# A change to a kernel

A Trainium2 kernel in Tile. Each change is traced through the code before it is run; then its result is given, and at the end why.

## The inputs

From the reference program:

~~~python
D_MODEL = 1024
BATCH = 1
SEQ = 512
DEPTH = 2
N_MIXERS = 2
N_CONV_LAYERS = (DEPTH + 1) // 2
N_MLA_LAYERS = DEPTH // 2
N_DENSE_LAYERS = (DEPTH + 1) // 2
N_MOE_LAYERS = DEPTH // 2
CONV_WIDTH = 3
N_HEADS = 8
QK_NOPE_DIM = 128
QK_ROPE_DIM = 64
QK_HEAD_DIM = QK_NOPE_DIM + QK_ROPE_DIM
V_HEAD_DIM = 128
Q_LORA_RANK = 384
KV_LORA_RANK = 256
ROPE_THETA = 10000.0
Q_BLOCK = 128
D_FF_DENSE = 2816
N_EXPERTS = 8
TOP_K = 2
D_FF_EXPERT = 2048
EPS = 1e-6
kernel_name = "hybrid_shortconv_mla_moe_trunk"
_drawn_inputs = setup_inputs
def setup_inputs(seed: int = 0) -> dict:
    key = jax.random.key(seed)
    ks = jax.random.split(key, 24)
    f32 = jnp.float32
    res_scale = (2 * DEPTH) ** -0.5
    def w(k, shape, fan_in, extra=1.0):
        return jax.random.normal(k, shape, f32) * (fan_in ** -0.5) * extra
    def gain(k, shape):
        return 1.0 + 0.02 * jax.random.normal(k, shape, f32)
    x = jax.random.normal(ks[0], (BATCH, SEQ, D_MODEL), f32)
    start = jax.random.randint(ks[1], (BATCH, 1), 0, 4096, dtype=jnp.int32)
    positions = (start + jnp.arange(SEQ, dtype=jnp.int32)[None, :]).astype(jnp.int32)
    return {
        "x": x,
        "positions": positions,
        "norm_mix": gain(ks[2], (DEPTH, D_MODEL)),
        "norm_ffn": gain(ks[3], (DEPTH, D_MODEL)),
        "conv_w_in": w(ks[4], (N_CONV_LAYERS, D_MODEL, 3 * D_MODEL), D_MODEL),
        "conv_w": w(ks[5], (N_CONV_LAYERS, CONV_WIDTH, D_MODEL), CONV_WIDTH),
        "conv_w_out": w(ks[6], (N_CONV_LAYERS, D_MODEL, D_MODEL), D_MODEL, res_scale),
        "mla_w_down": w(ks[7], (N_MLA_LAYERS, D_MODEL, Q_LORA_RANK + KV_LORA_RANK + QK_ROPE_DIM), D_MODEL),
        "mla_q_a_norm": gain(ks[8], (N_MLA_LAYERS, Q_LORA_RANK)),
        "mla_kv_a_norm": gain(ks[9], (N_MLA_LAYERS, KV_LORA_RANK)),
        "mla_w_uq": w(ks[10], (N_MLA_LAYERS, Q_LORA_RANK, N_HEADS * QK_HEAD_DIM), Q_LORA_RANK),
        "mla_w_ukv": w(ks[11], (N_MLA_LAYERS, KV_LORA_RANK, N_HEADS * (QK_NOPE_DIM + V_HEAD_DIM)), KV_LORA_RANK),
        "mla_q_norm": gain(ks[12], (N_MLA_LAYERS, QK_HEAD_DIM)),
        "mla_k_norm": gain(ks[13], (N_MLA_LAYERS, QK_HEAD_DIM)),
        "mla_w_o": w(ks[14], (N_MLA_LAYERS, N_HEADS * V_HEAD_DIM, D_MODEL), N_HEADS * V_HEAD_DIM, res_scale),
        "ffn_w_gate": w(ks[15], (N_DENSE_LAYERS, D_MODEL, D_FF_DENSE), D_MODEL),
        "ffn_w_up": w(ks[16], (N_DENSE_LAYERS, D_MODEL, D_FF_DENSE), D_MODEL),
        "ffn_w_down": w(ks[17], (N_DENSE_LAYERS, D_FF_DENSE, D_MODEL), D_FF_DENSE, res_scale),
        "moe_router": w(ks[18], (N_MOE_LAYERS, D_MODEL, N_EXPERTS), D_MODEL),
        "moe_w_gate": w(ks[19], (N_MOE_LAYERS, N_EXPERTS, D_MODEL, D_FF_EXPERT), D_MODEL),
        "moe_w_up": w(ks[20], (N_MOE_LAYERS, N_EXPERTS, D_MODEL, D_FF_EXPERT), D_MODEL),
        "moe_w_down": w(ks[21], (N_MOE_LAYERS, N_EXPERTS, D_FF_EXPERT, D_MODEL), D_FF_EXPERT, res_scale),
    }
def setup_inputs(seed=0):
    import zlib
    import numpy as np
    out = dict(_drawn_inputs(seed))
    spreads = {}
    factors = {'norm_ffn': 2.747,
     'mla_q_a_norm': 8.0,
     'mla_kv_a_norm': 7.525,
     'mla_q_norm': 8.0,
     'mla_k_norm': 8.0}
    for name, (base, spread) in spreads.items():
        noise = np.random.default_rng([zlib.crc32(name.encode()), seed]).standard_normal(out[name].shape)
        drawn = base * np.exp(spread * noise) if base else spread * noise
        out[name] = __import__('jax').numpy.asarray(drawn.astype(out[name].dtype))
    for name, factor in factors.items():
        out[name] = (out[name] * factor).astype(out[name].dtype)
    return out
~~~

## The kernel

This version passes the check below. Parts that the changes do not touch are left out, as marked.

~~~python
import math
from contextlib import ExitStack
from functools import partial
from itertools import chain
import concourse.bass as bass
import concourse.tile as tile
from concourse import mybir
from concourse.bass import ds
from concourse._compat import with_exitstack
F32 = mybir.dt.float32
F32R = mybir.dt.float32r
BF16 = mybir.dt.bfloat16
# ... lines 13 to 18 left out
P = 128
T = 512
D = 1024
NB = D // P
# ... lines 23 to 25 left out
NE = 8
# ... lines 27 to 45 left out
class Stream:
# ... lines 47 to 55 left out
    def load(self, parts=None):
        src, w, _, wt = self.chunks[self.n_raw]
        pool, n = self.ring.pop(0)
        self.ring.append((pool, n))
        t = pool.tile([P, wt], F32, name="w_raw", tag="w_raw", bufs=n)
# ... lines 61 to 70 left out
    def split_hi(self):
        k = self.n_split
        _, w, lo_dt, wt = self.chunks[k]
# ... lines 74 to 77 left out
    def split_lo(self):
        k = self.n_lo
        _, w, lo_dt, wt = self.chunks[k]
# ... lines 81 to 84 left out
    def split(self, parts=None, lag=False):
# ... lines 86 to 91 left out
        _, w, lo_dt, wt = self.chunks[k]
# ... lines 93 to 118 left out
    def block(self):
        if self.j == TW:
            self.chunk()
            self.j = 0
        s = slice(self.j * P, (self.j + 1) * P)
        self.j += 1
        return self.hi[self.k][:, s], self.lo[self.k][:, s]
class Blocks:
    def __init__(self, tiles):
        self.tiles = tiles
# ... lines 129 to 131 left out
def hybrid_trunk_kernel(ctx, tc, xT_in, pos_in, vecs_in, rope_g, invf_in, ident_in, cst_in, info_in, dslot_in,
                        tab_init, w_a, w_hp, w_o, router_in, w_moe, out):
    nc = tc.nc
    mm = nc.tensor.matmul
# ... lines 136 to 154 left out
    xT = right(xtctx, "xtpool").tile([P, NB, T], F32, name="xT")
    xpool = right(xctx, "xpool")
    ws = Stream(nc, right(wctx, "rpool"), right(wctx, "wpool"), chunks, 1, 2)
    ws.limit = n_dense
    ws.raw_limit = n_dense
# ... lines 160 to 162 left out
    for kb in range(NB):
# ... lines 164 to 183 left out
    rhl = cpool.tile([P, NB, 2 * NE], F32R, name="rhl")
    def constants(pool):
# ... lines 186 to 190 left out
        rt = pool.tile([P, NB, NE], F32, name="rt", bufs=1)
# ... lines 192 to 200 left out
        tt(rt, rt, vec[:, V_FFN1:V_FFN1 + NB][:, :, None].to_broadcast([P, NB, NE]), ALU.mult)
# ... lines 202 to 218 left out
    def rows3(pss, n, xh, xl, xb=None):
        at = [(ps, kc) for ps in pss for kc in range(n)]
        while at:
            m = min(len(at), TW - ws.j % TW)
            part, at = at[:m], at[m:]
            w = [ws.block() for _ in part]
            if xb is None:
                for (ps, kc), (wh, wl) in zip(part, w):
                    mm(ps, wh, xh[:, kc, :], start=kc == 0, stop=False)
                    mm(ps, wh, xl[:, kc, :], start=False, stop=False)
                    mm(ps, wl, xh[:, kc, :], start=False, stop=kc == n - 1)
                continue
            for (ps, kc), (wh, _) in zip(part, w):
                mm(ps, wh, xh[:, kc, :], start=kc == 0, stop=False)
                mm(ps, wh, xl[:, kc, :], start=False, stop=False)
            for (ps, kc), (_, wl) in zip(part, w):
                mm(ps, wl, xb[:, kc, :], start=False, stop=kc == n - 1)
# ... lines 236 to 255 left out
    def split_x(xs, kb, g, pool, xb=None):
        xh, xl, acc = xs
# ... lines 258 to 262 left out
    def tok_sums(ps, acc):
        for tb in range(TB):
            mm(ps[:, tb:tb + 1], acc[:, tb * P:(tb + 1) * P], ones[:, 0:1], start=True, stop=True)
    rctx = ExitStack()
    rope_pool = rctx.enter_context(tc.tile_pool(name="rope", bufs=1))
    with tc.tile_pool(name="dn", bufs=1) as dn, tc.tile_pool(name="dt", bufs=2) as dt, \
            tc.tile_pool(name="dps", bufs=8, space=PSUM) as dps:
        def psum():
            return dps.tile([P, T], F32, name="ps", tag="ps")
        def norm_bcast(acc):
            ps = psum()
            mm(ps, ones, acc, start=True, stop=True)
# ... lines 275 to 283 left out
        ps = psum()
        for i in range(10):
            mm(ps, warm[:, 0:P], warm, start=i == 0, stop=i == 9)
        xs = new_xs()
        xb = dn.tile([P, NB, T], BF16, name="xb")
        rows0 = [psum() for _ in range(3)]
        first = chain(ws.split(parts[0]), ws.split(parts[1]))
        ws.manual = True
        for kb in range(NB):
# ... lines 293 to 295 left out
            split_x(xs, kb, V_MIX0, dt, xb)
            w = [ws.block() for _ in rows0]
            for ps, (wh, _) in zip(rows0, w):
                mm(ps, wh, xs[0][:, kb, :], start=kb == 0, stop=False)
                mm(ps, wh, xs[1][:, kb, :], start=False, stop=False)
            for ps, (_, wl) in zip(rows0, w):
                mm(ps, wl, xb[:, kb, :], start=False, stop=kb == NB - 1)
        list(first)
        ws.manual = False
# ... lines 305 to 311 left out
        for i in range(NB):
            pc, pu, pb = rows0 if i == 0 else [psum() for _ in range(3)]
            if i:
                rows3([pc, pu, pb], NB, xs[0], xs[1], xb)
            if i == 0:
                r = norm_bcast(xs[2])
# ... lines 318 to 336 left out
        xs = new_xs()
        xb = dn.tile([P, NB, T], BF16, name="xb")
        for fos in PAIRS:
            rows = [psum() for _ in fos]
            rows3(rows, NB, gh, gl, gb)
            for fo, ps in zip(fos, rows):
                tt(xT[:, fo, :], ps, xT[:, fo, :], ALU.add)
                split_x(xs, fo, V_FFN0, dt, xb)
        for half in range(2):
# ... lines 346 to 348 left out
            for f in range(11):
                pg, pu = psum(), psum()
                rows3([pg, pu], NB, xs[0], xs[1], xb)
                if half == 0 and f == 0:
                    r = norm_bcast(xs[2])
                g = dt.tile([P, T], F32, name="t1")
                tt(g, pg, r, ALU.mult)
                act(g, g, AF.Silu)
                u = dt.tile([P, T], F32, name="t2")
                tt(u, pu, r, ALU.mult)
                tt(u, u, g, ALU.mult)
                nc.scalar.copy(ah[:, f, :], u)
                tt(al[:, f, :], u, ah[:, f, :].bitcast(F32), ALU.subtract)
                nc.scalar.copy(ab[:, f, :], u)
            if half == 1:
                xs = new_xs()
            for fos in PAIRS:
                rows = [psum() for _ in fos]
                rows3(rows, 11, ah, al, ab)
                for fo, ps in zip(fos, rows):
                    tt(xT[:, fo, :], ps, xT[:, fo, :], ALU.add)
                    if half == 1:
                        split_x(xs, fo, V_MIX1, dt)
    man = ExitStack()
    man.enter_context(tc.manual_schedule())
    ws.manual = True
    list(ws.load())
    mctx = ExitStack()
    mp = mctx.enter_context(tc.tile_pool(name="mp", bufs=1))
    mps = mctx.enter_context(tc.tile_pool(name="mps", bufs=8, space=PSUM))
    mt = mctx.enter_context(tc.tile_pool(name="mt", bufs=2))
    m1ctx = ExitStack()
    m1 = m1ctx.enter_context(tc.tile_pool(name="m1", bufs=1))
    def psum():
        return mps.tile([P, T], F32, name="ps", tag="ps")
    def small(shape, name, bufs=2):
        return spool.tile([P] + shape, F32, name=name, tag=f"s_{name}", bufs=bufs)
    def bc(ap, shape):
        return ap[:, :, None].to_broadcast(shape)
    def split_ps(hi, lo, ps, g=None):
        if g is None:
            return [lambda: nc.scalar.copy(hi, ps), lambda: tt(lo, ps, hi.bitcast(F32), ALU.subtract)]
        return [lambda: act(hi, ps, AF.Copy, scale=g),
                lambda: stt(lo, ps, g, hi.bitcast(F32), op0=ALU.mult, op1=ALU.subtract)]
    def split_next(n=4):
        k = ws.n_split
        w = ws.chunks[k][1]
        ws.hi[k], ws.lo[k] = [ws.pool.tile([P, CW], dt, name=t, tag=t, bufs=2)
                              for t, dt in (("w_hi", F32R), ("w_lo", ws.chunks[k][2]))]
        ws.n_split += 1
        ws.n_lo += 1
        def step(i):
            c = slice(i * w // n, (i + 1) * w // n)
            hi, raw = ws.hi[k][:, c], ws.raw[k][:, c]
            nc.scalar.copy(hi, raw)
            def low():
                tt(ws.lo[k][:, c], raw, hi.bitcast(F32), ALU.subtract)
                if i == n - 1:
                    del ws.raw[k]
                    if ws.n_raw < ws.raw_limit:
                        list(ws.load())
            return [low]
        return [partial(step, i) for i in range(n)]
    slot, due = [0], []
    def emit(*items):
        now = []
        for f in items:
            for n, stage in enumerate(f() or ()):
                now.append((slot[0] + 1 + n, stage))
        ready = [x for x in due if x[0] <= slot[0]]
        due[:] = [x for x in due if x[0] > slot[0]] + now
        for _, stage in sorted(ready, key=lambda x: x[0]):
            stage()
        slot[0] += 1
    ch = mp.tile([P, 5, T], F32R, name="ch")
    cl = mp.tile([P, 5, T], F32R, name="cl")
    acc_q = m1.tile([P, T], F32, name="acc_q")
    m = cpool.tile([P, 12], F32, name="m12")
    rs = cpool.tile([P, 12], F32, name="rs12")
    r1sq = cpool.tile([P, 4], F32, name="r1sq")
    ssr = cpool.tile([P, 4], F32, name="ssr")
    sc2 = cpool.tile([P, 8], F32, name="sc2")
    r1, s_cq, s_ckv = rs[:, 0:4], rs[:, 4:8], rs[:, 8:12]
    def down_mm():
# ... lines 433 to 440 stand in the diff
        def high():
            act(ch[:, i, :], ps, AF.Copy, scale=col(g))
            act(sq, ps, AF.Square)
        def low():
            stt(cl[:, i, :], ps, col(g), ch[:, i, :].bitcast(F32), op0=ALU.mult, op1=ALU.subtract)
            if sq is not acc:
                tt(acc, acc, sq, ALU.add)
        return [high, low]
    def token_scale(c, acc, n):
        ps = psum()
        tok_sums(ps[:, 0:4], acc)
        mc = m[:, c:c + 4]
        if c:
            tt(mc, ps[:, 0:4], r1sq, ALU.mult)
            ts(mc, mc, 1.0 / n, EPS, op0=ALU.mult, op1=ALU.add)
        else:
            ts(mc, ps[:, 0:4], 1.0 / n, EPS, op0=ALU.mult, op1=ALU.add)
        rsqrt_s(rs[:, c:c + 4], mc)
        if c:
            tt(rs[:, c:c + 4], rs[:, c:c + 4], r1, ALU.mult)
        else:
            tt(r1sq, r1, r1, ALU.mult)
    def rope(dst, src, nh, which, t0=0, nt=TB, tt=tt):
        t = [tables[:, which, i, t0:t0 + nt, None, :].to_broadcast([P, nt, nh, 32]) for i in range(4)]
        a = mt.tile([P, 4, 32], F32, name="ra", bufs=1).rearrange("p (t h) d -> p t h d", h=nh)
        b = mt.tile([P, 4, 32], F32, name="rb2", bufs=1).rearrange("p (t h) d -> p t h d", h=nh)
        x1, x2 = src[:, :, :, 0:32], src[:, :, :, 32:64]
        tt(a, x1, t[0], ALU.mult)
        tt(b, x2, t[1], ALU.mult)
        tt(dst[:, :, :, 0:32], a, b, ALU.subtract)
        tt(a, x2, t[2], ALU.mult)
        tt(b, x1, t[3], ALU.mult)
        tt(dst[:, :, :, 32:64], a, b, ALU.add)
    b8 = [P, TB, 2]
    class Pair:
        def __init__(s, hp):
            s.hp = hp
            s.n_h, s.n_o = (0, 1, 2, 4)[hp], (3, 5, 6, 7)[hp]
            s.qT, s.kT, s.qr, s.kr, s.p = {}, {}, {}, {}, {}
        def begin(s):
            s.q_sb = mp.tile([P, TB, 2, 192], F32, name="q_sb")
            s.k_sb = mp.tile([P, TB, 2, P], F32, name="k_sb")
            s.v = [mt.tile([P, TB, 2, P], F32R, name=n) for n in ("vh", "vl")]
            s.ssq, s.ssk = small([TB, 2], "ssq"), small([TB, 2], "ssk")
        def arenas(s):
            s.o = [t[:, 2 * (s.hp % 2):2 * (s.hp % 2) + 2, :] for t in o_ar]
            s.qr = [t[:, 0, :] for t in qk_ar]
            s.kr = [[t[:, 1, :], t[:, 2, :]] for t in qk_ar]
            s.qTl = [t[:, 3, :] for t in qk_ar]
        def kv(s, tb):
            wh, wl = ws.hi[NA + s.n_h], ws.lo[NA + s.n_h]
            t_s = slice(tb * P, (tb + 1) * P)
            ps = psum()
            for kc in range(2):
                w_s = slice(1152 + kc * 512, 1152 + (kc + 1) * 512)
                mm(ps, ch[:, 3 + kc, t_s], wh[:, w_s], start=kc == 0, stop=False)
                mm(ps, ch[:, 3 + kc, t_s], wl[:, w_s], start=False, stop=False)
                mm(ps, cl[:, 3 + kc, t_s], wh[:, w_s], start=False, stop=kc == 1)
            pv = ps.rearrange("p (h k d) -> p h k d", h=2, k=2)
            hi, lo = split_ps(s.v[0][:, tb], s.v[1][:, tb], pv[:, :, 1, :], s_ckv[:, tb:tb + 1])
            def high():
                nc.scalar.copy(s.k_sb[:, tb], pv[:, :, 0, :])
                for h in range(2):
                    junk = mt.tile([P, 192], F32, name="junk", bufs=1)
                    act(junk[:, 0:P], pv[:, h, 0, :], AF.Square, accum_out=s.ssk[:, tb, h:h + 1])
                hi()
            return [high, lo]
        def q(s, tb):
            wh, wl = ws.hi[NA + s.n_h], ws.lo[NA + s.n_h]
            t_s = slice(tb * P, (tb + 1) * P)
            ps = psum()[:, 0:384]
            for kc in range(3):
                w_s = slice(kc * 384, (kc + 1) * 384)
                mm(ps, ch[:, kc, t_s], wh[:, w_s], start=kc == 0, stop=False)
                mm(ps, ch[:, kc, t_s], wl[:, w_s], start=False, stop=False)
                mm(ps, cl[:, kc, t_s], wh[:, w_s], start=False, stop=kc == 2)
            def copy():
                nc.scalar.copy(s.q_sb[:, tb], ps.rearrange("p (h d) -> p h d", h=2))
                for h in range(2):
# ... lines 520 to 522 left out
        def k_scales(s):
# ... lines 524 to 536 left out
        def k_scaled(s):
            for h in range(2):
                tt(s.k_sb[:, :, h, :], s.k_sb[:, :, h, :], s.a_k[:, :, h:h + 1].to_broadcast([P, TB, P]), ALU.mult)
        def q_rope(s, i):
# ... lines 541 to 544 left out
        def q_scales(s):
# ... lines 546 to 552 left out
        def transposed(s, dst, src, g=None):
            ps = psum()
            for tb in range(TB):
                nc.tensor.transpose(ps[:, tb * P:(tb + 1) * P], src(tb), ident)
            return split_ps(dst[0], dst[1], ps, g)
        def tr_kr(s, h):
            return s.transposed(s.kr[h], lambda tb: s.krh[:, tb, h].rearrange("p u d -> p (u d)"))
        def tr_qr(s):
            ps = psum()
            for tb in range(TB):
                nc.tensor.transpose(ps[:, tb * P:(tb + 1) * P], s.qro[:, tb], ident)
            own = [slice(64 * h, 64 * h + 64) for h in range(2)]
            def high():
                for h in range(2):
                    nc.scalar.copy(s.qr[h][own[h], :], ps[own[h], :])
            def low():
                for h in range(2):
                    tt(s.qr[h][own[1 - h], :], ps[own[h], :], s.qr[h][own[h], :].bitcast(F32), ALU.subtract)
            return [high, low]
        def tr_k(s, h):
            s.kT[h] = [mt.tile([P, T], F32R, name=n) for n in ("kTh", "kTl")]
            return s.transposed(s.kT[h], lambda tb: s.k_sb[:, tb, h, :], col(V_KN))
        def tr_q(s, h):
            s.qT[h] = [mt.tile([P, T], F32R, name="qTh"), s.qTl[h]]
            return s.transposed(s.qT[h], lambda tb: s.q_sb[:, tb, h, 0:P], col(V_QN))
        def scores(s, h, qb):
            n = (qb + 1) * P
            q_s = slice(qb * P, n)
            ps = psum()
            i = 0
            for a, b in ((0, 0), (0, 1), (1, 0)):
                mm(ps[:, 0:n], s.qT[h][a][:, q_s], s.kT[h][b][:, 0:n], start=i == 0, stop=False)
                i += 1
            for k in s.kr[h]:
                mm(ps[:, 0:n], s.qr[h][:, q_s], k[:, 0:n], start=False, stop=False)
            mm(ps[:, q_s], ident_b, mask_b, start=False, stop=True)
            sc = ps[:, 0:n]
            mx, rsum = small([1], "mx", 4), small([1], "rsum", 4)
            sq_ap = s.s_q[:, qb, h:h + 1]
            p = s.p[h, qb] = mt.tile([P, T], F32, name="p", bufs=4)[:, 0:n]
            def high():
                nc.vector.tensor_reduce(mx, sc, axis=AX.X, op=ALU.max)
                ts(mx, mx, sq_ap, -1.0, op0=ALU.mult, op1=ALU.mult)
            def exp():
                act(p, sc, AF.Exp, bias=mx, scale=sq_ap, accum_out=rsum)
            def scale():
                nc.vector.reciprocal(rsum, rsum)
                ts(p, p, rsum, None, op0=ALU.mult)
            return [high, exp, scale]
        def probs(s, h, qb):
            p = s.p.pop((h, qb))
            if qb == 0:
                s.pt = [mp.tile([P, TB, T], F32R, name=n) for n in ("pth", "ptl")]
            n = (qb + 1) * P
            q_s = slice(qb * P, n)
            pt = psum()
            for kb in range(qb + 1):
                nc.tensor.transpose(pt[:, kb * P:(kb + 1) * P], p[:, kb * P:(kb + 1) * P], ident)
            hi, lo = [t[:, 0:qb + 1, q_s] for t in s.pt]
            return split_ps(hi, lo, pt[:, 0:n].rearrange("p (k q) -> p k q", q=P))
        def values(s, h):
            ps = psum()
            vh, vl = s.v
            for kb in range(TB):
                k_s = slice(kb * P, T)
                mm(ps[:, k_s], vh[:, kb, h, :], s.pt[0][:, kb, k_s], start=kb == 0, stop=False)
                mm(ps[:, k_s], vh[:, kb, h, :], s.pt[1][:, kb, k_s], start=False, stop=False)
                mm(ps[:, k_s], vl[:, kb, h, :], s.pt[0][:, kb, k_s], start=False, stop=kb == TB - 1)
            return split_ps(s.o[0][:, h, :], s.o[1][:, h, :], ps)
        def out_mm(s, ps, fo):
            wh, wl = ws.hi[NA + s.n_o], ws.lo[NA + s.n_o]
            for h in range(2):
                b_s = slice((2 * fo + h) * P, (2 * fo + h + 1) * P)
                mm(ps, wh[:, b_s], s.o[0][:, h, :], start=h == 0, stop=False)
                mm(ps, wh[:, b_s], s.o[1][:, h, :], start=False, stop=False)
                mm(ps, wl[:, b_s], s.o[0][:, h, :], start=False, stop=h == 1)
        def out_row(s, fo):
            ps = psum()
            s.out_mm(ps, fo)
            return [lambda: tt(xT[:, fo, :], ps, xT[:, fo, :], ALU.add)]
    pairs = [Pair(hp) for hp in range(4)]
    p0, p1 = pairs[0:2]
# ... lines 635 to 642 stand in the diff
        for tb in range(TB):
            nc.tensor.transpose(pst[:, tb * 64:(tb + 1) * 64], kr_raw[0:64, tb * P:(tb + 1) * P], ident[0:64, 0:64])
        def copy():
            nc.vector.tensor_copy(kr_t, pst[:, 0:256].rearrange("p (t d) -> p t d", t=TB))
        def rest():
            rope(kr, kr_t[:, :, None, :], 1, 1)
            for tb in range(TB):
                junk = mt.tile([P, 192], F32, name="junk", bufs=1)
                act(junk[:, 0:64], kr_t[:, tb, :], AF.Square, accum_out=ssr[:, tb:tb + 1])
            tt(ssr, ssr, r1sq, ALU.mult)
        return [copy, rest]
    def kv_scale():
        token_scale(8, acc_kv, 256)
        tt(sc2[:, 4:8], s_ckv, s_ckv, ALU.mult)
    def q_scale():
        token_scale(4, acc_q, 384)
        tt(sc2[:, 0:4], s_cq, s_cq, ALU.mult)
    kr_raw = mt.tile([P, T], F32, name="kr_raw", tag="p", bufs=4)
    kr_t = m1.tile([P, TB, 64], F32, name="kr_t")
# ... lines 662 to 702 stand in the diff
                  W=(4, 6, 7, 8, 17, 21, 22, 24))] * 2,
           dict(n=16, S=(0, 1, 2, 3, 8, 9, 10, 11), T=(4, 5, 6, 7, 12, 13, 14, 15), V=11, W=(3, 5, 7, 9))]
    def later(f, *args):
        return lambda: [partial(f, *args)]
    def plan(hp):
        cur, nxt, prv, y = pairs[hp], pairs[hp + 1] if hp < 3 else None, pairs[hp - 1] if hp else None, lay[hp]
        f = [[] for _ in range(y["n"])]
        def put(i, *fs):
            f[i].extend(fs)
        if prv:
            put(2, partial(prv.values, 1))
            put(0 if nxt else 3, *tr(cur, "k1", "q1"))
            put(1 if nxt else 4, *tr(cur, "kr1"))
        put(y["V"], partial(cur.values, 0))
        for i, (n_s, n_t) in enumerate(zip(y["S"], y["T"])):
            put(n_t, partial(cur.probs, *divmod(i, TB)))
# ... lines 719 to 732 stand in the diff
            put(1, nxt.begin, kv[hp + 1][0])
            put(3, kv[hp + 1][1])
            put(4, kv[hp + 1][2])
            put(5, kv[hp + 1][3])
            put(6, later(nxt.k_scales))
            put(7, q[hp + 1][0])
            put(8, q[hp + 1][1])
            put(10, q[hp + 1][2])
            put(10, later(nxt.k_scaled))
            put(11, q[hp + 1][3])
            put(9, later(nxt.q_rope, 0))
            put(12, later(nxt.q_rope, 1))
            put(13, *tr(nxt, "k0"))
            put(14, *tr(nxt, "kr0"))
            put(17, *tr(nxt, "q0"))
            put(21, later(nxt.q_scales))
            put(23, *tr(nxt, "qr"))
            for i, fo in zip((12, 15, 18, 19, 21, 22, 25, 26), o):
                put(i, fo)
        else:
            for i, fo in zip((5, 6, 7, 9, 13, 14), o):
                put(i, fo)
        return f
    todo = []
    for hp in range(4):
        for i, fs in enumerate(plan(hp)):
            if i in lay[hp]["W"]:
                todo = todo or split_next()
                fs = fs + [todo.pop(0)]
            emit(*fs)
    emit(partial(pairs[2].out_row, 6))
    emit(partial(pairs[2].out_row, 7))
    emit()
    emit(partial(pairs[3].values, 1))
    while due:
        emit()
    acc = xpool.tile([P, T], F32, name="acc")
    mctx.close()
    rctx.close()
    mraw = ctx.enter_context(tc.tile_pool(name="mraw", bufs=1, reuse_waits="tile"))
    wmoe = ctx.enter_context(tc.tile_pool(name="wmoe", bufs=1, reuse_waits="tile"))
    fp = ctx.enter_context(tc.tile_pool(name="fp", bufs=2, reuse_waits="tile"))
    octx, pctx = ExitStack(), ExitStack()
    ot = octx.enter_context(tc.tile_pool(name="ot", bufs=2, reuse_waits="tile"))
    lps = pctx.enter_context(tc.tile_pool(name="lps", bufs=1, space=PSUM, reuse_waits="tile"))
    ops = pctx.enter_context(tc.tile_pool(name="ops", bufs=6, space=PSUM, reuse_waits="tile"))
    plt = lps.tile([P, T], F32, name="plt")
    misc = lps.tile([P, T], F32, name="misc")
    pl = misc[:, 0:64].rearrange("p (t k e) -> p t k e", t=TB, k=2)
    pss = misc[:, 64:64 + TB]
    pc = misc[:, 72:112].rearrange("p (t e) -> p t e", e=NE)
    ws.k, ws.ring, ws.raw_limit = n_dense - 1, [(mraw, 5)] * 5, len(chunks)
    for _ in range(5):
        list(ws.load())
    split = {}
    def logits(fo):
        xh, xl = split.pop(fo)
        mm(plt[0:2 * NE, :], rhl[:, fo, :], xh, start=fo == 0, stop=False)
        mm(plt[0:NE, :], rhl[:, fo, 0:NE], xl, start=False, stop=fo == NB - 1)
    ws.pool, ws.ahead, ws.limit, ws.manual = wmoe, 2, len(chunks), True
    pieces = ws.split([256] * 8, True)
    for fo in range(NB):
        ps = ops.tile([P, T], F32, name="ps", tag="ps")
        pairs[3].out_mm(ps, fo)
        if fo >= 2:
            logits(fo - 2)
        tt(xT[:, fo, :], ps, xT[:, fo, :], ALU.add)
        xh = ot.tile([P, T], F32R, name="xhr", bufs=3)
        xl = ot.tile([P, T], F32R, name="xlr", bufs=3)
        nc.scalar.copy(xh, xT[:, fo, :])
        if fo > 0:
            pxh, pxl = split[fo - 1]
            tt(pxl, xT[:, fo - 1, :], pxh.bitcast(F32), ALU.subtract)
        split[fo] = xh, xl
        sq = acc if fo == 0 else ot.tile([P, T], F32, name="sq", tag="sq")
        act(sq, xT[:, fo, :], AF.Square)
        if 0 < fo < NB - 1:
            nc.gpsimd.tensor_tensor(acc, acc, sq, ALU.add)
        if fo < NB - 1:
            next(pieces)
    tt(xl, xT[:, NB - 1, :], xh.bitcast(F32), ALU.subtract)
# ... lines 814 to 816 left out
    tr = [[None, quarter(part, 1)] for part in "hl"]
    hps = []
    def rows_mm(i, ps=None):
        hf, tb = divmod(i, TB)
        ps = ps or ops.tile([P, T], F32, name="ps", tag="ps")
# ... lines 822 to 824 left out
    def rows_ev(i):
        hf, tb = divmod(i, TB)
        hi, lo = tr[0][hf][:, tb, :], tr[1][hf][:, tb, :]
# ... lines 828 to 830 left out
        hf, tb = divmod(i, TB)
# ... lines 832 to 836 left out
    logits(NB - 2)
    logits(NB - 1)
# ... lines 839 to 847 left out
    for tb in range(TB):
        nc.tensor.transpose(misc[:, tb * 2 * NE:(tb + 1) * 2 * NE], lgt[:, tb * P:(tb + 1) * P],
                            ident[0:2 * NE, 0:2 * NE])
    for tb in range(TB):
        t_s = slice(tb * P, (tb + 1) * P)
        mm(pss[:, tb:tb + 1], acc[:, t_s], ones[:, 0:1], start=tb == 0, stop=tb == TB - 1)
    rows_mm(5)
    idle = lps.tile([P, T], F32, name="plt")
    def keep_warm(n):
        for _ in range(n):
            mm(idle, ones_b, ones_b[:, None, :].to_broadcast([P, TB, P]), start=True, stop=True)
# ... lines 859 to 863 left out
    class Expert:
# ... lines 865 to 873 left out
        def find(s, e):
            ps = tps.tile([P, T], F32, name="tp", tag="tp")[:, 0:16].rearrange("p (k h i) -> p k h i", k=2, h=2)
            for k, c in enumerate((0, 3 + 3 * e)):
                for hf in range(s.nh):
                    for tb in range(TB):
                        mm(ps[0:s.hc, k, hf, 0:3], s.oh[:, tb, hf * s.hc:(hf + 1) * s.hc], info[:, tb, c:c + 3],
# ... lines 880 to 902 left out
        def load_mm(s, g):
            if g == 0:
                s.hold()
            f0, f1 = g, g + 1 if g < LOADS - 1 else NB
# ... lines 907 to 912 left out
        def load_ev(s, g):
            f0, f1 = g, g + 1 if g < LOADS - 1 else NB
# ... lines 915 to 920 left out
        def hidden_mm(s, f):
# ... lines 922 to 926 left out
            for w, x, n in ((hi, s.xe, 2 * s.cap), (lo, s.xb, s.cap)):
                for i in range(2):
                    for kc in range(NB):
                        b = (i * NB + kc) * P
                        mm(s.ps[:, i, 0:n], w[:, b:b + P], x[:, kc], start=w is hi and kc == 0,
                           stop=w is lo and kc == NB - 1)
# ... lines 933 to 947 left out
        def down_mm(s, k):
            hi, lo = s.chunk()
            kq = k % 4
            if s.nh == 1:
                if kq == 0:
                    s.dp = gps.tile([P, 2, T], F32, name="gu", tag="gu")[0:s.cap, 0]
                for j in range(4):
                    for part in range(2):
                        mm(s.dp, s.ae[:, 4 * kq + j, part, :], hi[:, j * T:(j + 1) * T],
                           start=kq + j + part == 0, stop=False)
                for j in range(4):
                    mm(s.dp, s.ab[:, 4 * kq + j, :], lo[:, j * T:(j + 1) * T], start=False, stop=kq + j == 6)
                return
            if kq == 0:
                s.dp = [gps.tile([P, 2, T], F32, name="gu", tag="gu") for _ in range(2)]
            for qs in ((0, 1), (2, 3)) if kq == 3 else ((0, 1, 2, 3),):
                for w, x, n in ((hi, s.ae, 2 * s.cap), (lo, s.ab, s.cap)):
                    for q in qs:
                        for j in range(4):
                            b = j * T + q * P
                            mm(s.dp[q // 2][:, q % 2, 0:n], w[:, b:b + P], x[:, 4 * kq + j],
                               start=w is hi and kq + j == 0, stop=w is lo and kq + j == 6)
        def down_add(s, half):
            if half == 0:
                if s.nh == 1:
                    s.yt = late[0].tile([P, 2, D], F32, name="yt", bufs=1)
                else:
                    s.y = late[0].tile([P, NB, CAP], F32, name="y")[:, :, 0:s.cap]
# ... lines 976 to 998 left out
    ws.grow(ctx.enter_context(tc.tile_pool(name="mraw2", bufs=1, reuse_waits="tile")), 1)
# ... lines 1000 to 1010 left out
    for part in range(2):
        tr[part][0] = quarter("hl"[part], 0)
# ... lines 1013 to 1018 left out
    ts(m4, pss, 1.0 / D, EPS, op0=ALU.mult, op1=ALU.add)
# ... lines 1020 to 1030 left out
    mm(pc, tri, sel, start=True, stop=False)
    for tb in range(TB):
        mm(pc[:, tb + 1:, :], ones_b, sel[:, tb:tb + 1, :].to_broadcast([P, TB - tb, NE]), start=False, stop=tb == TB - 1)
# ... lines 1034 to 1044 left out
    for tb in range(TB):
        ts(oh1[:, tb], iota[:, 0:c0], pos[:, tb, 0:1], None, op0=ALU.is_equal)
    ex[0].select(pos[:, :, 0:1])
    xe2 = ep.tile([P, NB, 2, 2, CAP], F32R, name="xe", bufs=1)
    xb2 = ep.tile([P, NB, 2, CAP], BF16, name="xb", bufs=1)
# ... lines 1050 to 1056 left out
    for part, op in enumerate((ALU.bypass, ALU.add)):
        for hf in range(2):
            nc.gpsimd.dma_start(hrow.rearrange("(t p) d -> p t d", p=P)[:, :, hf * T:(hf + 1) * T],
                                tr[part][hf].bitcast(F32), accum_op=op)
    picked = {}
    def pick(f, part):
        if part == 0:
            picked[f] = ops.tile([P, T], F32, name="ps", tag="ps")[:, 0:c0]
        for tb in range(TB):
            mm(picked[f], tr[part][f // 4][:, tb, (f % 4) * P:(f % 4 + 1) * P], oh1[:, tb],
               start=part == 0 and tb == 0, stop=part == 1 and tb == TB - 1)
    pick(0, 0)
    for f in range(NB):
        if f < NB - 1:
# ... lines 1071 to 1115 left out
        at = tmp([NO], "at")
        nc.vector.tensor_reduce(at, eq, axis=AX.X, op=ALU.add)
        tt(perm, at[:, None, :].to_broadcast([P, NO, NO]), place[:, :, None].to_broadcast([P, NO, NO]), ALU.is_equal)
        tt(eq, perm, iota[:, None, NS - 1:NE - 1].to_broadcast([P, NO, NO]), ALU.mult)
        nc.vector.tensor_reduce(at, eq, axis=AX.X, op=ALU.add)
# ... lines 1121 to 1159 left out
        at = fp.tile([P, 2], F32, name="row2f", bufs=1)[0:last.cap]
# ... lines 1161 to 1174 left out
    for e in range(NE):
        x, nxt, prv = ex[e], ex[e + 1] if e + 1 < NE else None, ex[e - 1] if e else None
        for c in range(24):
            storing = prv and prv.nh == 2 and 0 < c < 5
            loading = nxt and NF <= c < NF + LOADS
            if storing:
                prv.store_mm(c - 1)
            if loading:
                nxt.load_mm(c - NF)
# ... lines 1184 to 1190 left out
            else:
                x.down_mm(c - NF)
# ... lines 1193 to 1196 left out
                if c % 4 == 3:
                    (x.down_add if nxt else last_store)((c - NF) // 4)
            if storing:
                prv.store_ev(c - 1)
            if loading:
                nxt.load_ev(c - NF)
# ... lines 1203 to 1206 left out
            if not nxt and c == 11:
# ... lines 1208 to 1216 left out
            if e == 0:
# ... lines 1218 to 1223 left out
                if c in (2, 3):
                    nxt.select(posn[:, :, 0:1], (2 * c - 4, 2 * c - 3))
# ... lines 1226 to 1234 left out
            if nxt and c == (3 if prv and prv.nh == 1 else 6):
                nxt.find(e + 1)
                nxt.gather()
# ... lines 1238 to 1240 left out
    with tc.For_i(0, any_extra, 3):
# ... lines 1242 to 1247 left out
        slot = ep.tile(sh3, F32, name="slot", bufs=1)
# ... lines 1249 to 1257 left out
        for tb in range(TB):
# ... lines 1259 to 1262 left out
        with tc.For_i(0, NE, 1) as e:
            n_chunk = nc.values_load(extra[0:1, ds(e, 1)], min_val=0, max_val=3)
            with tc.For_i(0, n_chunk, 1) as i:
# ... lines 1266 to 1286 left out
                for k in range(NB):
                    x.down_mm(k)
# ... lines 1289 to 1292 left out
                    x.store_ev(g)
                    if g % 2:
                        x.store(g // 2)
def rope_tables(tc, cpool, mt, pos_in, invf_in, rope_g):
    nc = tc.nc
    act = nc.scalar.activation
    tt = nc.vector.tensor_tensor
    ts = nc.vector.tensor_scalar
    stt = nc.vector.scalar_tensor_tensor
    rg = cpool.tile([P, 128], F32, name="rg")
    nc.sync.dma_start(rg, rope_g)
    posi = cpool.tile([P, TB], I32, name="posi")
    nc.sync.dma_start(posi, pos_in)
    invf = cpool.tile([P, 32], F32, name="invf")
    nc.sync.dma_start(invf, invf_in)
    posf = cpool.tile([P, TB], F32, name="posf")
    nc.vector.tensor_copy(posf, posi)
    sh = [P, TB, 32]
    ang = mt.tile(sh, F32, name="ang")
    k = mt.tile(sh, F32, name="angk")
    tt(ang, posf[:, :, None].to_broadcast(sh), invf[:, None, :].to_broadcast(sh), ALU.mult)
    magic = 1.5 * 2.0 ** 23
    ts(k, ang, 1.0 / (2.0 * math.pi), magic, op0=ALU.mult, op1=ALU.add)
    ts(k, k, -magic, None, op0=ALU.add)
    rest = 2.0 * math.pi
    for i in range(6):
        q = 2.0 ** (-3 - 6 * i)
        piece = math.floor(rest / q) * q if i < 5 else rest
        rest -= piece
        stt(ang, k, -piece, ang, op0=ALU.mult, op1=ALU.add)
    lim = 3.1415925
    ts(ang, ang, lim, -lim, op0=ALU.min, op1=ALU.max)
    sin = mt.tile(sh, F32, name="sin")
    cos = mt.tile(sh, F32, name="cos")
    act(sin, ang, AF.Sin)
    act(cos, ang, AF.Sin, scale=0.5)
    tt(cos, cos, cos, ALU.mult)
    ts(cos, cos, -2.0, 1.0, op0=ALU.mult, op1=ALU.add)
    tab = cpool.tile([P, 2, 4, TB, 32], F32, name="ropetab")
    for w in range(2):
        g1 = rg[:, w * 64:w * 64 + 32][:, None, :].to_broadcast(sh)
        g2 = rg[:, w * 64 + 32:w * 64 + 64][:, None, :].to_broadcast(sh)
        tt(tab[:, w, 0], cos, g1, ALU.mult)
        tt(tab[:, w, 1], sin, g2, ALU.mult)
        tt(tab[:, w, 2], cos, g2, ALU.mult)
        tt(tab[:, w, 3], sin, g1, ALU.mult)
    return tab
def _host(inp):
    import numpy as np
    a = {k: np.asarray(v) for k, v in inp.items()}
    f = np.float32
    def fm(v):
        return np.ascontiguousarray(v.reshape(-1, P).T)
    def blocks(w):
        k, n = w.shape
        return w.reshape(k // P, P, n // P, P).transpose(2, 0, 1, 3)
    def pack(b):
        b = b.reshape(-1, TW, P, P)
        return b.transpose(0, 2, 1, 3).reshape(-1, P, TW * P)
    x = a["x"][0]
    xT = np.ascontiguousarray(x.T.reshape(NB, P, T).transpose(1, 0, 2))
    pos = np.ascontiguousarray(a["positions"].reshape(TB, P).T)
    qn, kn = a["mla_q_norm"][0], a["mla_k_norm"][0]
    vecs = np.concatenate([fm(a["norm_mix"][0]), fm(a["norm_ffn"][0]), fm(a["norm_mix"][1]), fm(a["norm_ffn"][1]),
                           fm(a["conv_w"][0][0]), fm(a["conv_w"][0][1]), fm(a["conv_w"][0][2]),
                           fm(a["mla_q_a_norm"][0]), fm(a["mla_kv_a_norm"][0]), fm(qn[:128]), fm(kn[:128])], 1)
    assert vecs.shape == (P, NV)
    rope_g = np.ascontiguousarray(np.broadcast_to(np.concatenate([qn[128:], kn[128:]])[None], (P, 128)))
    invf = np.ascontiguousarray(np.broadcast_to(
        (10000.0 ** (-np.arange(0, 64, 2) / 64.0)).astype(f)[None], (P, 32)))
    ident = np.eye(P, dtype=f)
    ci = blocks(a["conv_w_in"][0])
    ci = np.stack([ci[8:16], ci[16:24], ci[0:8]], 1)
    ci = np.concatenate([ci[0].transpose(1, 0, 2, 3).reshape(-1, P, P), ci[1:].reshape(-1, P, P)])
    co = blocks(a["conv_w_out"][0]).reshape(-1, P, P)
    g, u, d = (blocks(a[n][0]) for n in ("ffn_w_gate", "ffn_w_up", "ffn_w_down"))
    ff = []
    for h in range(2):
        s = slice(11 * h, 11 * h + 11)
# ... lines 1372 to 1378 stand in the diff
    w_hp = np.concatenate([uq, ukv], 2)
    w_o = blocks(a["mla_w_o"][0]).reshape(NB, 4, 2, P, P).transpose(1, 0, 2, 3, 4)
    w_o = pack(w_o.reshape(-1, P, P))
    router = np.ascontiguousarray(a["moe_router"][0].reshape(NB, P, NE).transpose(1, 0, 2))
    w_moe = np.empty((NE, 24, P, TW * P), f)
    for e in range(NE):
        g, u = (blocks(a[n][0, e]) for n in ("moe_w_gate", "moe_w_up"))
        w_moe[e, :16] = pack(np.stack([g, u], 1).reshape(-1, P, P))
        w_moe[e, 16:] = (a["moe_w_down"][0, e].reshape(4, 4, P, 2, T).transpose(3, 0, 2, 1, 4).reshape(8, P, TW * P))
    w_moe = w_moe.reshape(NE * 24, P, TW * P)
    tri = np.triu(np.ones((P, P), f), 1)
    causal = np.where(np.arange(P)[None, :] <= np.arange(P)[:, None], 0.0, -1e30).astype(f)
    ebase = np.broadcast_to((np.arange(NE) * ROWS - 1).astype(f)[None], (P, NE))
    lower = np.arange(NE)[None, :] < np.arange(NE)[:, None]
    least = np.broadcast_to(np.where(lower, f(0), np.finfo(f).tiny).reshape(1, 64), (P, 64))
    tok = np.arange(T, dtype=f).reshape(TB, P).T
    iota = np.broadcast_to(np.arange(1, CAP + 1, dtype=f)[None], (P, CAP))
    info = np.zeros((P, TB, 3), f)
    info[:, :, 0] = np.arange(P)[:, None]
    info[:, :, 1] = (np.arange(TB) * P)[None]
    info[:, :, 2] = 1.0
    dslot = (T + np.arange(2) * HC + np.arange(P)[:, None]).astype(f)
    short = np.broadcast_to((CAP - np.array(CAPS)).astype(f)[None], (P, NE))
    place = np.broadcast_to(np.array(RANKS, f)[None], (P, NO))
    cst = np.ascontiguousarray(np.concatenate([tri, causal, ebase, least, tok, short, place, iota], 1))
    tab = np.zeros((NE * ROWS, 16), np.int32)
    tab[:, 1] = T + np.arange(NE * ROWS) % CAP
    return dict(xT_in=xT, pos_in=pos, vecs_in=vecs, rope_g=rope_g, invf_in=invf, ident_in=ident, cst_in=cst,
                info_in=info, dslot_in=dslot, tab_init=tab, w_a=w_a, w_hp=w_hp, w_o=w_o,
                router_in=router, w_moe=w_moe)
def kernel(**inputs):
    import concourse.bacc as _bacc
    import concourse.tile as _tile
    import numpy as _np
    from concourse.bass_utils import run_bass_kernel_spmd as _run
    nc = _bacc.Bacc("TRN2", target_bir_lowering=False, num_devices=1)
    arrays, args = {}, {}
    for name, a in _host(inputs).items():
        a = _np.ascontiguousarray(a)
        arrays[name] = a
        args[name] = nc.dram_tensor(name, a.shape, mybir.dt.from_np(a.dtype), kind="ExternalInput").ap()
    args["out"] = nc.dram_tensor("out", (T + CAP, D), F32, kind="ExternalOutput").ap()
    with _tile.TileContext(nc) as tc:
        hybrid_trunk_kernel(tc, **args)
    r = _run(nc, [arrays], core_ids=[0])
    return _np.ascontiguousarray(r.results[0]["out"][:T]).reshape(1, T, D)
~~~

## The check

Each version is built for the chip and then run in the instruction-level simulator with its race detector on. The run must end, and the outputs must be finite and agree with the reference within bounds. A version can fail by a data race, a semaphore race, a deadlock, NaN or inf, wrong values, a read of memory that it has not written, or a refusal by the build. The simulator fills memory that was never written with NaN and refuses most reads of bytes that still belong to an earlier tile. Tile gives a tile its slot at its first write; tiles of one tag take their slots in the order in which the code first writes them, while other ready work may be reordered; a deadlock over slots is found when the kernel is built.

## Change 1, to the kernel above

~~~diff
--- before.py
+++ after.py
@@ -433,8 +433,19 @@
         ps = psum()
         rows3([ps], NB, xs[0], xs[1])
         return ps
-    def down(i):
-        ps = down_mm()
+    def first_two():
+        pss = [psum() for _ in range(2)]
+        w = [[ws.block() for _ in range(NB)] for _ in pss]
+        for kcs in (range(NB - 1), (NB - 1,)):
+            for ps, blocks in zip(pss, w):
+                for kc in kcs:
+                    wh, wl = blocks[kc]
+                    mm(ps, wh, xs[0][:, kc, :], start=kc == 0, stop=False)
+                    mm(ps, wh, xs[1][:, kc, :], start=False, stop=False)
+                    mm(ps, wl, xs[0][:, kc, :], start=False, stop=kc == NB - 1)
+        return kr_row(pss[0]) + down(0, pss[1])
+    def down(i, ps=None):
+        ps = ps or down_mm()
         acc = acc_q if i < 3 else acc_kv
         sq = acc if i in (0, 3) else mt.tile([P, T], F32, name="sq", tag="p", bufs=4)
         g = V_QA + i
@@ -635,8 +646,7 @@
     def tr(p, *names):
         return [partial(getattr(p, "tr_" + n[:-1]), int(n[-1])) if n[-1].isdigit() else getattr(p, "tr_" + n)
                 for n in names]
-    def kr_row():
-        ps = down_mm()
+    def kr_row(ps):
         return [lambda: nc.scalar.copy(kr_raw, ps)]
     def kr_transposed():
         pst = psum()
@@ -662,41 +672,39 @@
     kr = mp.tile([P, TB, 1, 64], F32, name="kr")
     kv, q = [[[partial(g, tb) for tb in range(TB)] for g in gs] for gs in ([p.kv for p in pairs], [p.q for p in pairs])]
     emit(*split_next())
-    emit(kr_row)
+    emit(first_two)
     emit(partial(token_scale, 0, xs[2], D))
     acc_kv = xpool.tile([P, T], F32, name="acc")
-    emit(partial(down, 3))
+    emit(partial(down, 1))
     emit(kr_transposed)
     emit(*split_next())
-    emit(partial(down, 4))
-    emit()
-    emit()
-    emit(partial(down, 0))
-    emit(kv_scale)
+    emit(partial(down, 2))
     emit(*split_next())
     p0.begin()
-    emit(partial(down, 1))
-    emit(kv[0][0])
-    emit(kv[0][1])
-    emit(partial(down, 2))
+    emit(partial(down, 3))
+    emit(partial(down, 4), q_scale)
     w = split_next()
-    emit(kv[0][2], w[0])
-    emit(kv[0][3], w[1])
+    emit(q[0][0], w[0])
+    emit(q[0][1], w[1])
+    emit(q[0][2], w[2], kv_scale)
+    emit(q[0][3], w[3], partial(p0.q_rope, 0))
     o_ar = [quarter(part, 0) for part in "hl"]
     qk_ar = [quarter(part, 1) for part in "hl"]
     for p in pairs:
         p.arenas()
-    emit(q[0][0], q_scale, w[2])
-    emit(q[0][1], p0.k_scales, w[3])
-    emit(q[0][2])
-    emit(q[0][3], p0.k_scaled)
+    emit(kv[0][0])
+    emit(kv[0][1], partial(p0.q_rope, 1))
+    emit(kv[0][2], *tr(p0, "q0"))
+    emit(kv[0][3], *tr(p0, "q1"))
     p1.begin()
-    emit(kv[1][0])
-    emit(*tr(p0, "k0", "k1"), partial(p0.q_rope, 0), partial(p0.q_rope, 1))
-    emit(*tr(p0, "kr0", "q0"), kv[1][1], p0.q_scales)
-    emit(*tr(p0, "qr", "kr1", "q1"))
+    emit(*tr(p0, "qr"), q[1][0])
+    emit(q[1][1], p0.k_scales)
+    emit(q[1][2], p0.q_scales)
+    emit(q[1][3], p0.k_scaled)
+    emit(*tr(p0, "k0"), kv[1][0])
+    emit(*tr(p0, "k1", "kr0"))
+    emit(kv[1][1])
     emit(kv[1][2])
-    emit(kv[1][3])
     m1ctx.close()
     lay = [dict(n=15, S=(0, 1, 2, 3, 7, 8, 9, 10), T=(4, 5, 6, 7, 11, 12, 13, 14), V=11, W=(6, 9, 11, 13)),
            *[dict(n=28, S=(0, 3, 6, 9, 14, 17, 20, 23), T=(4, 7, 10, 13, 18, 21, 24, 27), V=16,
@@ -719,14 +727,13 @@
             f[n_s].insert(0 if nxt and hp else len(f[n_s]), partial(cur.scores, *divmod(i, TB)))
         o = [partial(prv.out_row, fo) for fo in range(NB)] if prv else None
         if hp == 0:
-            for i, tb in ((0, 0), (2, 1), (4, 2), (5, 3)):
-                put(i, q[1][tb])
-            put(1, later(nxt.k_scales))
-            put(3, later(nxt.k_scaled))
-            put(5, later(nxt.q_rope, 0))
+            put(0, later(nxt.q_rope, 0))
+            put(1, kv[1][3], later(nxt.q_rope, 1))
+            put(3, *tr(cur, "kr1"))
+            put(4, later(nxt.k_scales))
+            put(5, later(nxt.k_scaled))
             put(7, *tr(nxt, "k0"))
-            put(8, later(nxt.q_rope, 1), *tr(nxt, "kr0"))
-            put(9, later(nxt.q_scales))
+            put(9, *tr(nxt, "kr0"), later(nxt.q_scales))
             put(11, *tr(nxt, "q0"))
             put(12, *tr(nxt, "qr"))
         elif nxt:
@@ -1372,7 +1379,7 @@
         ff.append(np.stack([g[s], u[s]], 1).reshape(-1, P, P))
         ff.append(d[:, s].reshape(-1, P, P))
     wd = a["mla_w_down"][0]
-    md = blocks(np.concatenate([wd[:, 640:], wd[:, 640:], wd[:, 384:640], wd[:, :384]], 1)).reshape(-1, P, P)
+    md = blocks(np.concatenate([wd[:, 640:], wd[:, 640:], wd[:, :640]], 1)).reshape(-1, P, P)
     w_a = pack(np.concatenate([ci, co] + ff + [md]))
     uq = a["mla_w_uq"][0].reshape(3, P, 4, 384).transpose(2, 1, 0, 3).reshape(4, P, 1152)
     ukv = a["mla_w_ukv"][0].reshape(2, P, 4, 512).transpose(2, 1, 0, 3).reshape(4, P, 1024)
~~~

### Trace

1. The hunks.
- Hunk 1: new `first_two` opens two `ps` banks of `mps` (8 slots), takes 16 blocks from `ws.block()` before any matmul (tags `w_hi`, `w_lo`), and returns `kr_row(pss[0]) + down(0, pss[1])`; `down` gains `ps=None`.
- Hunk 2: `kr_row` receives its bank as an argument.
- Hunk 3: the prologue is reordered: `down` runs 0 to 4 (before: 3, 4, 0, 1, 2), q before kv; touches `ch`, `cl`, `acc_q`, `acc_kv`, tag `p`, `rs`, `sc2`, `q_sb`, `k_sb`, `ps`.
- Hunk 4: `plan(0)` loses `q[1][*]`, gains `kv[1][3]` and `tr(cur, "kr1")`, and moves the steps for `nxt`.
- Hunk 5: host order of `md` becomes kr, kr, `wd[:, :640]`.

2. Weight order. `md` keeps 64+64+640 = 768 columns, six column blocks: kr twice, q0, q1, q2, kv0, kv1. Device order is `pss[0]` (kr), `down(0)`, then 1, 2, 3, 4, with `g = V_QA + i`. `kv` reads `ch[:, 3 + kc]` and `q` reads `ch[:, kc]`. Host and device agree.

3. Chunks. TW is left out; `CW` must hold offsets up to 1152+1024 = 2176, and `out_mm` reaches block 2·7+1 = 15, so `w_o` chunks carry TW = 16 blocks. The 48 `md` blocks make three chunks if aligned: before them stand 192 + 64 + 2·(176+88) = 784 = 49·16 blocks, so they are. `first_two` takes exactly one chunk, so all 16 slices stay in one `w_hi` slot. Splits: chunk A before `first_two`; B before `down(1)`, used by 1 and 2; C before `down(3)`, used by 3 and 4; the fourth (`w`, pair 0) after `down(4)`. With `bufs=2`, C reuses A's slot and the fourth reuses B's, whose matmuls are already issued.

4. `emit` timing. A stage n returned in slot s becomes due at s+1+n and runs after the items of that slot's `emit`. Numbering the prologue: slot 0 `split_next` writes `hi`; its four `low` stages are due at slot 1. Slot 1 is `emit(first_two)`, whose items are traced before the ready stages. Does `mm(ps, wl, ...)` in `first_two` read `ws.lo[k]` before `low` writes it? By these lines, yes: `ready` runs only after the loop over `items`. The passing code has `emit(*split_next())` followed at once by `emit(kr_row)` with `rows3`, which reads `wl` the same way, so this reading needs resolving.

5. Resolution. The loop is `for n, stage in enumerate(f() or ()): now.append((slot[0] + 1 + n, stage))`, and `due[:] = ... + now`; `ready` is taken before `now` joins. So a stage returned in slot 0 does run at the end of slot 1, after `first_two`. The open matter is which chunk `ws.block()` hands out. Count of `split_next` calls: before, four in the prologue, the third ahead of `down(1)`; consumers were kr and 3 (A), 4 and 0 (B), 1 and 2 (C). Each of the first three splits stood directly before the first user of the chunk of the same rank, and `w[3]`'s low came after `kv[0][0]` read `NA + n_h`. That is only possible if splits run one chunk ahead: the third split is pair 0's chunk, read by `kv[0][0]` two slots later, and the fourth is pair 1's (`n_h` = 1). Step 3 is corrected: A is split earlier by the stream, and the four calls give B, C, pair 0, pair 1.

6. Corrected trace. Slot 0 splits B (low at 1), first read `down(1)` slot 3. Slot 5 splits C into A's slot, A last read in slot 1; low at 6; first read `down(3)` slot 8. Slot 7 splits pair 0's chunk into B's slot; B's last read is `down(2)`, slot 6; low at 8; first read `q[0][0]` slot 10. Slots 10 to 13 split pair 1's chunk into C's slot; C's last read is `down(4)`, slot 9; last low at 14; first read `q[1][0]` slot 18. Every write precedes its read.

7. `first_two` stages. The list is [copy kr, high, low]: due 2, 3, 4. The two groups interleave in separate live tiles, hence separate banks, each with `start=kc == 0`. `kr_raw` is written at slot 2 and read by `kr_transposed` at slot 4. `token_scale(0)` in slot 2 sets `r1`, `r1sq`; `rest` runs at slot 6.

8. `acc_q`. `down(0)` high (slot 3) writes `acc_q` by `Square`. `down(1)` at slot 3: high at 4, low at 5 adds; `down(2)` slot 6: low at 8. `q_scale` is an item of slot 9, after the last add. `acc_kv`: `down(3)` slot 8, high 9; `down(4)` slot 9, high 10, low 11; `kv_scale` is slot 12. `cl[:, 2]` (slot 8) precedes `q[0][0]` (10); `cl[:, 4]` (11) precedes `kv[0][0]` (14). Tag `p` holds `kr_raw` and three `sq`, four in 4 slots.

9. Pair 0. q copies land at slots 11 to 14. `q_rope(0)` is an item of slot 13, with tb 0, 1 written (11, 12); `q_rope(1)` at 15, after tb 3 (14). Its body is left out; the `[P, 4, 32]` temporaries with two heads fit two token blocks a call. `tr_q` at 16, 17 reads all four blocks; `tr_qr` at 18. `q_rope` precedes `q_scales` (20) as in `plan`. `kv[0][3]` slot 17, high 18, `k_scales` 19, `k_scaled` 21, `k0` 22, `k1`, `kr0` 23.

10. Single-slot tiles. `q_sb` and `k_sb` sit in `mp`, bufs=1. `q[1][0]` slot 18 writes p1's `q_sb` at 19; p0's last printed read is `tr_q(1)` at 17. Whether `p0.q_scales` (20) reads `q_sb` is left out; `ssq` has 2 slots. `kv[1][0]` slot 22 writes `k_sb` at the end of slot 23, after the item `tr_k(1)` of slot 23 reads p0's. That closes narrowly. `krh`, made in left-out `k_scales`, is last read for p0 at plan slot 3 and rewritten at 5.

11. `plan(0)`. `kr0` high/low are due 24, 25; `scores(0,0)` is slot 26. `kr1` at plan 3 writes at 4, 5; head 1 scores start at 7. `kv[1][3]` plan 1, high 2, `k_scales` runs at 5, `k_scaled` 6, `k0` 7. `kTh` has 2 slots: p1's k0 is written at 8, after head 0's scores end at 3. p1's `kr0` at 9 writes at 10, into arena `kr[0]`, apart from head 1's. `qr` at 12 follows the last score at 10. The split at plan 6 reuses pair 0's slot, last read slot 17.

12. PSUM. Each bank is evacuated within three slots; slots 14 to 26 open at most two each (14:1, 16:2, 17:2, 18:2, 22:2, 23:2), under eight live, plus any in left-out bodies.

13. No fault was followed to a failure. The riskiest new access is the write of p1's `k_sb` against p0's `tr_k(1)`, closed by `emit(*tr(p0, "k1", "kr0"))` tracing its items before the due stage. The forecast is a pass, with the left-out scale and rope bodies as the remaining doubt.

Verdict before the run: it passes the check (chance of passing: 80 in 100).

### Result

The version passed the check. It also gave the right result on a Trainium2 chip.

## Why change 1 passed

A near version deadlocked:

~~~text
DeadlockException: Deadlock detected!
Tile w_raw_4370 (needed by I-4371, InstDMACopy from kernel.py::64) is waiting for a slot of tag 'w_raw' (without tag= or offset=, a tile's tag is its name) of pool 'rpool' (bufs=2); all of that tag's slots are held by w_raw_3710, w_raw_3855.
Tile k_sb_3920 (needed by I-3968, InstTensorCopy from kernel.py::513) is waiting for a slot of tag 'k_sb' (without tag= or offset=, a tile's tag is its name) of pool 'mp' (bufs=1); all of that tag's slots are held by k_sb_3674.
If the tiles on a line above must be live at the same time, raise bufs= for their tag or give some of them another tag.
  line 1429, in kernel: with _tile.TileContext(nc) as tc:
~~~

From that version to this one:

~~~diff
--- before.py
+++ after.py
@@ -698,12 +698,12 @@
     emit(kv[0][3], *tr(p0, "q1"))
     p1.begin()
-    emit(*tr(p0, "qr"), kv[1][0])
-    emit(kv[1][1], p0.k_scales)
-    emit(kv[1][2], p0.q_scales)
-    emit(kv[1][3], p0.k_scaled)
-    emit(*tr(p0, "k0"), q[1][0])
-    emit(*tr(p0, "kr0", "k1"))
-    emit(q[1][1])
-    emit(q[1][2])
+    emit(*tr(p0, "qr"), q[1][0])
+    emit(q[1][1], p0.k_scales)
+    emit(q[1][2], p0.q_scales)
+    emit(q[1][3], p0.k_scaled)
+    emit(*tr(p0, "k0"), kv[1][0])
+    emit(*tr(p0, "k1", "kr0"))
+    emit(kv[1][1])
+    emit(kv[1][2])
     m1ctx.close()
     lay = [dict(n=15, S=(0, 1, 2, 3, 7, 8, 9, 10), T=(4, 5, 6, 7, 11, 12, 13, 14), V=11, W=(6, 9, 11, 13)),
@@ -728,12 +728,11 @@
         o = [partial(prv.out_row, fo) for fo in range(NB)] if prv else None
         if hp == 0:
-            put(1, q[1][3])
+            put(0, later(nxt.q_rope, 0))
+            put(1, kv[1][3], later(nxt.q_rope, 1))
             put(3, *tr(cur, "kr1"))
-            put(1, later(nxt.k_scales))
-            put(3, later(nxt.k_scaled))
-            put(5, later(nxt.q_rope, 0))
+            put(4, later(nxt.k_scales))
+            put(5, later(nxt.k_scaled))
             put(7, *tr(nxt, "k0"))
-            put(8, later(nxt.q_rope, 1), *tr(nxt, "kr0"))
-            put(9, later(nxt.q_scales))
+            put(9, *tr(nxt, "kr0"), later(nxt.q_scales))
             put(11, *tr(nxt, "q0"))
             put(12, *tr(nxt, "qr"))
~~~

The tightest spot is `k_sb`. Each `Pair.begin` makes it in `mp` (bufs=1), so p0's and p1's tiles share one slot. Tile gives that slot at the first write, and p1's write must wait until every reader of p0's tile is done. The last printed reader of p0's `k_sb` is `tr_k(1)`, an item of `emit(*tr(p0, "k1", "kr0"))`, slot 23. Pair 1's first write is the `high` stage of `kv[1][0]`, opened in slot 22 and traced after slot 23's items. So the readers are traced before the write that takes their slot.

The near version put `kv[1][0]` beside `tr(p0, "qr")`, slot 18, so its copy was traced in slot 19. That is before `p0.k_scaled` (21) and both k transposes (22, 23). The message names it: `k_sb_3920` waits for tag `k_sb`, held by `k_sb_3674`, which is p0's, the only `k_sb` tile made before p1's. Line 513 in the message is the `nc.scalar.copy(s.k_sb[:, tb], ...)` in `kv`. The region runs under `tc.manual_schedule()`. The cycle is likely that the copy waits at the head of its queue while work behind it is needed before p0's readers can finish. The message does not print the cycle. The `w_raw` line is likely downstream of the same stall.

The rule comes from the message and the check, and the order comes from the code of `emit`. That deadlock was found at build, so no program reached a chip.

The trace in hindsight. Step 10 decided it: `kv[1][0]` in slot 22 writes `k_sb` after slot 23's `tr_k(1)`. The near run confirms this access as the risk, as step 13 ranked it.

Step 3 is false in "chunk A before `first_two`": that split gives chunk B, as step 5 corrected. Step 3 is also false in calling the fourth split pair 0's and in giving it B's slot: it is pair 1's chunk and takes C's slot, as steps 5 and 6 corrected. Step 4's "yes" is false too: the `low` stages due at slot 1 write chunk B, not the chunk that `first_two` reads. Step 12's list skips slots that may also open two banks: 19 and 20, if `k_scales` and `q_scales` use PSUM, and their bodies are left out.

Steps 3 and 5 inferred TW = 16 and the earlier split of chunk A from printed uses, because the lines that set them are left out. Steps 9 and 10 rested on the unprinted `q_rope`, `q_scales` and `k_scales`. The pass settles that the later `p0.q_scales` does not block p1's `q_sb`.

To carry over. When a change reorders stages that share a single-slot tag between consecutive users, place the next tile's first write against the last read of the previous tile, counting deferred stages in the slot where they are actually traced.
